# A change to a kernel

A Trainium2 kernel in raw Bass. Each change is traced through the code before it is run; then its result is given, and at the end why.

## The reference

~~~python
import jax, jax.numpy as jnp
from jax import lax
import numpy as np
D_MODEL = 1024
BATCH = 1
SEQ = 1024
DEPTH = 1
N_META = 16
BLOCK = 128
META_PAD = BLOCK - N_META
CONV_CH = 256
CONV_K = 31
POOL_CH = 256
POOL_WINDOWS = (2, 4, 8, 16)
POOL_GROUPS = 4
POOL_GC = POOL_CH // POOL_GROUPS
POOL_OUT = D_MODEL // POOL_GROUPS
ATT_HEADS = 4
HEAD_DIM = 128
ATT_W = ATT_HEADS * HEAD_DIM
N_BRANCH = 3
D_IN = 2 * CONV_CH + POOL_CH + 3 * ATT_W + N_BRANCH * D_MODEL
D_FF = 3 * D_MODEL
FFN_K = 3
EPS = 1e-6
kernel_name = "hybrid_conv_pool_stickbreak_gated"
def rms_norm(x, g):
    x32 = x.astype(jnp.float32)
    y = x32 * lax.rsqrt(jnp.mean(x32 * x32, axis=-1, keepdims=True) + EPS)
    return y.astype(x.dtype) * g
def layer_norm(x, g, b):
    x32 = x.astype(jnp.float32)
    mu = jnp.mean(x32, axis=-1, keepdims=True)
    xc = x32 - mu
    y = xc * lax.rsqrt(jnp.mean(xc * xc, axis=-1, keepdims=True) + EPS)
    return y.astype(x.dtype) * g + b
def causal_dwconv(x, w, b):
    k, c = w.shape
    y = lax.conv_general_dilated(
        x, w[:, None, :].astype(x.dtype), window_strides=(1,), padding=[(k - 1, 0)],
        dimension_numbers=("NWC", "WIO", "NWC"), feature_group_count=c)
    return y + b
def conv_module(u, dw_w, dw_b, ln_g, ln_b, w_out, b_out):
    a, gate = jnp.split(u, 2, axis=-1)
    h = a * jax.nn.sigmoid(gate)
    h = causal_dwconv(h, dw_w, dw_b)
    h = layer_norm(h, ln_g, ln_b)
    h = jax.nn.silu(h)
    return h @ w_out + b_out
def pool_mixer(p, w_grp, scale):
    b, l, _ = p.shape
    p32 = p.astype(jnp.float32)
    csum = jnp.cumsum(p32, axis=1)
    pos = jnp.arange(l, dtype=jnp.float32)[:, None]
    groups = []
    for g, w in enumerate(POOL_WINDOWS):
        sl = slice(g * POOL_GC, (g + 1) * POOL_GC)
        cg = csum[..., sl]
        lag = jnp.pad(cg, ((0, 0), (w, 0), (0, 0)))[:, :l]
        mean = (cg - lag) / jnp.minimum(pos + 1.0, float(w))
        groups.append(mean - p32[..., sl])
    pooled = jnp.stack(groups, axis=2).astype(p.dtype)
    y = jnp.einsum("blgc,gcd->blgd", pooled, w_grp).reshape(b, l, D_MODEL)
    return y * scale
def stick_breaking_attention(q, k, v):
    b, l, h, dh = q.shape
    pad = ((0, 0), (META_PAD, 0), (0, 0), (0, 0))
    qp = jnp.pad(q.astype(jnp.float32) * (HEAD_DIM ** -0.5), pad).transpose(0, 2, 1, 3)
    kp = jnp.pad(k.astype(jnp.float32), pad).transpose(0, 2, 1, 3)
    vp = jnp.pad(v.astype(jnp.float32), pad).transpose(0, 2, 1, 3)
    lp = l + META_PAD
    n_blocks = lp // BLOCK
    tri = jnp.asarray(np.tril(np.ones((BLOCK, BLOCK), np.float32), -1))
    outs = []
    for i in range(n_blocks):
        nk = i + 1
        kl = nk * BLOCK
        qb = qp[:, :, i * BLOCK:(i + 1) * BLOCK]
        z = jnp.einsum("bhqd,bhkd->bhqk", qb, kp[:, :, :kl])
        qpos = i * BLOCK + jnp.arange(BLOCK)
        kpos = jnp.arange(kl)
        valid = (kpos[None, :] < qpos[:, None]) & (kpos[None, :] >= META_PAD)
        log_keep = jnp.where(valid, jax.nn.log_sigmoid(-z), 0.0)
        lk = log_keep.reshape(b, h, BLOCK, nk, BLOCK)
        within = jnp.einsum("bhqnj,js->bhqns", lk, tri)
        blk_sum = jnp.sum(lk, axis=-1)
        blk_tri = jnp.asarray(np.tril(np.ones((nk, nk), np.float32), -1))
        later = jnp.einsum("bhqm,mn->bhqn", blk_sum, blk_tri)
        log_keep_after = (within + later[..., None]).reshape(b, h, BLOCK, kl)
        a = jnp.where(valid, jnp.exp(z + log_keep + log_keep_after), 0.0)
        outs.append(jnp.einsum("bhqk,bhkd->bhqd", a, vp[:, :, :kl]))
    out = jnp.concatenate(outs, axis=2)
    out = out.transpose(0, 2, 1, 3).reshape(b, lp, h * dh)[:, META_PAD:]
    return out.astype(q.dtype)
def gated_conv_mlp(x, w_up, dw_w, dw_b, w_down):
    u = x @ w_up
    u = causal_dwconv(u, dw_w, dw_b)
    gate, val = jnp.split(u, 2, axis=-1)
    return (jax.nn.gelu(gate) * val) @ w_down
def _w(key, shape, fan_in):
    return jax.random.normal(key, shape, jnp.float32) * (fan_in ** -0.5)
def setup_inputs(seed: int = 0) -> dict:
    key = jax.random.key(seed)
    ks = jax.random.split(key, 24)
    L = DEPTH
    return {
        "x": jax.random.normal(ks[0], (BATCH, SEQ, D_MODEL), jnp.float32),
        "meta": jax.random.normal(ks[1], (N_META, D_MODEL), jnp.float32),
        "norm1": 1.0 + 0.02 * jax.random.normal(ks[2], (L, D_MODEL), jnp.float32),
        "w_in": _w(ks[3], (L, D_MODEL, D_IN), D_MODEL),
        "conv_dw_w": _w(ks[4], (L, CONV_K, CONV_CH), CONV_K),
        "conv_dw_b": 0.02 * jax.random.normal(ks[5], (L, CONV_CH), jnp.float32),
        "conv_ln_g": 1.0 + 0.02 * jax.random.normal(ks[6], (L, CONV_CH), jnp.float32),
        "conv_ln_b": 0.02 * jax.random.normal(ks[7], (L, CONV_CH), jnp.float32),
        "w_conv_out": _w(ks[8], (L, CONV_CH, D_MODEL), CONV_CH),
        "b_conv_out": 0.02 * jax.random.normal(ks[9], (L, D_MODEL), jnp.float32),
        "w_pool_grp": _w(ks[10], (L, POOL_GROUPS, POOL_GC, POOL_OUT), POOL_GC),
        "pool_scale": 1.0 + 0.02 * jax.random.normal(ks[11], (L, D_MODEL), jnp.float32),
        "w_attn_out": _w(ks[12], (L, ATT_W, D_MODEL), ATT_W),
        "w_o": _w(ks[13], (L, D_MODEL, D_MODEL), D_MODEL),
        "norm2": 1.0 + 0.02 * jax.random.normal(ks[14], (L, D_MODEL), jnp.float32),
        "w_up": _w(ks[15], (L, D_MODEL, 2 * D_FF), D_MODEL),
        "ffn_dw_w": _w(ks[16], (L, FFN_K, 2 * D_FF), FFN_K),
        "ffn_dw_b": 0.02 * jax.random.normal(ks[17], (L, 2 * D_FF), jnp.float32),
        "w_down": _w(ks[18], (L, D_FF, D_MODEL), D_FF),
        "final_norm": 1.0 + 0.02 * jax.random.normal(ks[19], (D_MODEL,), jnp.float32),
    }
def reference(x, meta, norm1, w_in, conv_dw_w, conv_dw_b, conv_ln_g, conv_ln_b, w_conv_out, b_conv_out,
              w_pool_grp, pool_scale, w_attn_out, w_o, norm2, w_up, ffn_dw_w, ffn_dw_b, w_down, final_norm):
    b = x.shape[0]
    h = jnp.concatenate([jnp.broadcast_to(meta[None].astype(x.dtype), (b, N_META, D_MODEL)), x], axis=1)
    l = h.shape[1]
    splits = [2 * CONV_CH, 2 * CONV_CH + POOL_CH, 2 * CONV_CH + POOL_CH + ATT_W,
              2 * CONV_CH + POOL_CH + 2 * ATT_W, 2 * CONV_CH + POOL_CH + 3 * ATT_W]
    for i in range(DEPTH):
        hn = rms_norm(h, norm1[i])
        proj = hn @ w_in[i]
        u_conv, u_pool, q, k, v, gates = jnp.split(proj, splits, axis=-1)
        y_a = conv_module(u_conv, conv_dw_w[i], conv_dw_b[i], conv_ln_g[i], conv_ln_b[i],
                          w_conv_out[i], b_conv_out[i])
        y_b = pool_mixer(u_pool, w_pool_grp[i], pool_scale[i])
        att = stick_breaking_attention(q.reshape(b, l, ATT_HEADS, HEAD_DIM),
                                       k.reshape(b, l, ATT_HEADS, HEAD_DIM),
                                       v.reshape(b, l, ATT_HEADS, HEAD_DIM))
        y_c = att @ w_attn_out[i]
        g = jax.nn.sigmoid(gates).reshape(b, l, N_BRANCH, D_MODEL)
        mixed = g[:, :, 0] * y_a + g[:, :, 1] * y_b + g[:, :, 2] * y_c
        h = h + mixed @ w_o[i]
        h = h + gated_conv_mlp(rms_norm(h, norm2[i]), w_up[i], ffn_dw_w[i], ffn_dw_b[i], w_down[i])
    return rms_norm(h, final_norm)[:, N_META:]
_drawn_inputs = setup_inputs
def setup_inputs(seed=0):
    import zlib
    import numpy as np
    out = dict(_drawn_inputs(seed))
    spreads = {}
    factors = {'norm1': 3.889,
     'conv_dw_b': 23.767,
     'conv_ln_g': 60.136,
     'conv_ln_b': 64.0,
     'b_conv_out': 46.184,
     'pool_scale': 6.392,
     'norm2': 13.122,
     'ffn_dw_b': 12.816,
     'final_norm': 8.053}
    for name, (base, spread) in spreads.items():
        noise = np.random.default_rng([zlib.crc32(name.encode()), seed]).standard_normal(out[name].shape)
        drawn = base * np.exp(spread * noise) if base else spread * noise
        out[name] = __import__('jax').numpy.asarray(drawn.astype(out[name].dtype))
    for name, factor in factors.items():
        out[name] = (out[name] * factor).astype(out[name].dtype)
    return out
~~~

## The kernel

This version passes the check below. Parts that the changes do not touch are left out, as marked.

~~~python
import concourse.bass as bass
from concourse import mybir
from contextlib import ExitStack
def hybrid_trunk_kernel(nc, x, meta, norm1, w_in, conv_dw_w, conv_dw_b, conv_ln_g, conv_ln_b, w_conv_out,
                        b_conv_out, w_pool_grp, pool_scale, w_attn_out, w_o, norm2, w_up, ffn_dw_w,
                        ffn_dw_b, w_down, final_norm, out):
    f32, f32r = mybir.dt.float32, mybir.dt.float32r
    ALU, ACT = mybir.AluOpType, mybir.ActivationFunctionType
    COPY = ACT.Copy
    P = 128
    SEQ, DM = x.shape[1], x.shape[2]
    NMETA = meta.shape[0]
    T = NMETA + SEQ
    KC = DM // P
    NT = -(-T // P)
    TP = NT * P
    REST = T - (NT - 1) * P
    TAPS, CONV = conv_dw_w.shape[1], conv_dw_w.shape[2]
    CC = CONV // P
    GRPS, GC, GOUT = w_pool_grp.shape[1:]
    POOLC = GRPS * GC
    WINDOWS = (2, 4, 8, 16)
    ATTW = w_attn_out.shape[1]
    DH = P
    HEADS = ATTW // DH
    FF = w_down.shape[1]
    FC = FF // P
    FTAPS = ffn_dw_w.shape[1]
    EPS = 1e-6
    SCALE = float(DH) ** -0.5
# ... lines 31 to 37 stand in the diff
    TILES = [(i, n) for i in range(T // QW) for n in reversed(range((QW * (i + 1) - 2) // P + 1))]
    LAST = [n == 0 for _, n in TILES]
    FIRST = [k == 0 or TILES[k - 1][0] != TILES[k][0] for k in range(len(TILES))]
    MASKED = [P * n + P - 1 >= QW * i for i, n in TILES]
    NS = len(TILES)
    STEPS = NS * HEADS
# ... lines 44 to 51 stand in the diff
    C_CW = C_CB + 3 * CC
    C_FW = C_CW + TAPS * CC
    C_FB = C_FW + FTAPS * 2 * FC
    NCOL = C_FB + 2 * FC
    SLOT_Q0 = 2 * CC
    SLOT_ATT = SLOT_Q0 + 3
    SLOT_MIX = SLOT_ATT + 3 * (HEADS - 1) + POOLC // P
    SLOT_OUT = SLOT_MIX + 4 * KC
    SLOT_FFN = SLOT_OUT + KC
    HALF_SLOTS = 6 + KC // 2
    SLOT_END = SLOT_FFN + 2 * FC + FC // 3 * (KC // 2)
    UNIT_Q0 = NU * SLOT_Q0
    UNIT_ATT = UNIT_Q0 + 3 * NU
# ... lines 65 to 109 left out
    with ctx:
# ... lines 111 to 126 left out
        stat = take("stat", [P, 4 * NT])
# ... lines 128 to 137 left out
        R = base[0]
        U, UP = T * B, TP * B
        assert R + 20 * T * B <= nc.sbuf_usable_end, (R, nc.sbuf_usable_end)
        xn = place("xn", [P, NT, DM], f32, R)
# ... lines 142 to 149 left out
        v_hi = place("v_hi", [P, NT, DH], f32r, R_V)
        v_lo = place("v_lo", [P, NT, DH], f32r, R_V + UP)
# ... lines 152 to 186 left out
        x_again = place("x_again", [P, NT - 1, DM], f32, ATT)
        h2 = place("h2", [P, KC, T], f32, R)
        x_last = place("x_last", [P, DM], f32, R + 8 * U)
# ... lines 190 to 204 left out
        psum = ctx.enter_context(nc.psum_tensor("psum", [P, 8, 512], f32))
        PZ, PU, PO = [3, 4], [5, 6], 7
        def sem(name):
            return ctx.enter_context(nc.semaphore(name))
        x_in = [sem(f"x_in{g}") for g in range(3)]
# ... lines 210 to 215 left out
        ident_set = sem("ident_set")
# ... lines 217 to 233 left out
        hn_done = sem("hn_done")
        w_hi_done = sem("w_hi_done")
        w_lo_done = sem("w_lo_done")
        unit_done = sem("unit_done")
        act_freed = sem("act_freed")
        dve_freed = sem("dve_freed")
# ... lines 240 to 300 left out
        def unit_bank(j):
            return j % NU
        @block.sync
        def _(sp_eng):
            e = sp_eng
            def load(n, src, dst, again=0):
                if not (isinstance(n, int) and n < 2):
                    e.wait_ge(w_lo_done, n - 1)
                e.dma_start(dst, src).then_inc(raw_in[again], 16)
            def at_col(value):
                if isinstance(value, int):
                    return value
                return e.snap(value)
            def w_tile(w, col, width=P):
                return w[0].rearrange("(k p) n -> p k n", p=P)[:, :, bass.ds(col, width)]
            def full(s):
                return raw[s][:, :, :]
            first = NMETA
# ... lines 319 to 329 stand in the diff
                load(2 * c + 1, w_tile(w_in, CONV + c * P), full(1), 1)
            for j, col in enumerate((COL_V, COL_K, COL_Q)):
                n = SLOT_Q0 + j
                load(n, w_tile(w_in, col), full(n % 2), n % 2)
            for h in range(HEADS):
                cs = [c + (h + 1) * DH for c in (COL_V, COL_K, COL_Q)] if h < HEADS - 1 else \
                     [COL_POOL + c * P for c in range(POOLC // P)]
                for j, col in enumerate(cs):
                    n = slot_att(h, j)
                    load(n, w_tile(w_in, col), full(n % 2), n % 2)
            def load_gate(c, br):
                col = at_col(c * P + (COL_GATE + br * DM))
                e.wait_ge(w_lo_done, c * 4 + (SLOT_MIX + br - 1))
# ... lines 343 to 357 left out
            e.wait_ge(unit_done, UNIT_OUT)
# ... lines 359 to 361 left out
            e.dma_start(x_again[:, 1:NT - 1, :],
                        x[0, a:a + (NT - 2) * P, :].rearrange("(i p) d -> p i d", p=P)).then_inc(x_again_in, 16)
            e.dma_start(x_last[0:REST, :], x[0, SEQ - REST:SEQ, :]).then_inc(x_again_in, 16)
# ... lines 365 to 391 left out
                e.wait_ge(stored[s], 16 * len(range(s, SEQ // P, 3)))
        @block.gpsimd
        def _(e):
            def split_lo(n):
                s = n % 2
                e.wait_ge(w_hi_done, n + 1)
                e.tensor_tensor(wl[s][:, :, :], raw[s][:, :, :], wh[s][:, :, :].bitcast(f32), ALU.subtract)\
                    .then_inc(w_lo_done, 1)
            def split_lo_at(s, n, tiles=KC):
                e.wait_ge(w_hi_done, n + 1)
                e.tensor_tensor(wl[s][:, 0:tiles, :], raw[s][:, 0:tiles, :], wh[s][:, 0:tiles, :].bitcast(f32),
                                ALU.subtract).then_inc(w_lo_done, 1)
# ... lines 404 to 410 stand in the diff
            e.wait_ge(masks32_set, 1)
            e.affine_select(out=mask32[:, 0, :], in_=mask32[:, 0, :], compare_op=ALU.is_ge, fill=0.0, base=0,
                            pattern=[[-1, P]], channel_multiplier=1).then_inc(masks32_set, 1)
            e.affine_select(out=mask32[:, 1, :], in_=mask32[:, 1, :], compare_op=ALU.is_gt, fill=0.0, base=0,
                            pattern=[[1, P]], channel_multiplier=-1).then_inc(masks32_set, 1)
            e.memset(glu[:, :, 0:TAPS - 1], 0.0).then_inc(glu_pad_set, 1)
            e.iota(inv_cnt[:, :, :], pattern=[[0, CC], [1, LEFT]], base=1, channel_multiplier=0,
                   allow_small_or_imprecise_dtypes=True).then_inc(cnt_set, 1)
            split_lo(0)
            split_lo(1)
            e.wait_ge(xt_done, KC * len(GROUPS))
            for s in range(2):
# ... lines 423 to 435 left out
            def lo_pieces(t):
                for n, piece in split_pieces(t, 2, len(PIECES)):
# ... lines 438 to 441 left out
                    if piece == len(PIECES) - 1:
                        ins.then_inc(w_lo_done, 1)
# ... lines 444 to 488 left out
        def _(e):
            raw_count = [0, 0]
            def split_hi(n, tiles=KC, dmas=1):
                s = n % 2
                raw_count[s] += 16 * dmas
                e.wait_ge(raw_in[s], raw_count[s])
                if n >= 2:
                    e.wait_ge(unit_done, slot_left(n - 2))
                e.activation(wh[s][:, 0:tiles, :], raw[s][:, 0:tiles, :], COPY).then_inc(w_hi_done, 1)
            def split_hi_at(s, left, raw_value, tiles=KC):
                e.wait_ge(raw_in[s], raw_value)
                e.wait_ge(unit_done, left)
                e.activation(wh[s][:, 0:tiles, :], raw[s][:, 0:tiles, :], COPY).then_inc(w_hi_done, 1)
            def rows_in(slot, at, count, src):
                e.dma_start(rows[at:at + count, slot, :], src).then_inc(params_in, 16)
            n_params = 0
            for at, p in ((C_N1, norm1), (C_N2, norm2), (C_BC, b_conv_out), (C_PS, pool_scale)):
                rows_in(0, at, KC, p[0].rearrange("(k p) -> k p", p=P))
                n_params += 1
            for at, p in ((C_CB, conv_dw_b), (C_LG, conv_ln_g), (C_LB, conv_ln_b)):
                rows_in(0, at, CC, p[0].rearrange("(k p) -> k p", p=P))
                n_params += 1
            rows_in(0, C_CW, TAPS * CC, conv_dw_w[0].rearrange("t (k p) -> (t k) p", p=P))
            fw = ffn_dw_w[0].rearrange("t (k p) -> (t k) p", p=P)
            rows_in(1, 0, P, fw[0:P, :])
# ... lines 514 to 520 stand in the diff
                        e.wait_ge(cols_set, 1)
                    e.wait_ge(xt_done, n + 1)
                    e.activation(hn_hi[:, k, c0:c0 + cn], psum[:, 3 + n % 4, 0:cn], COPY,
# ... lines 524 to 539 stand in the diff
            split_hi(1)
            for g in range(3):
                if g < 2:
                    token_stats(g + 1)
                hn_hi_group(g)
# ... lines 545 to 556 stand in the diff
                e.wait_ge(unit_done, u + 1)
                e.activation(dst[:, t0:t0 + tw], psum[:, unit_bank(u), 0:tw], COPY, scale=scale)\
                    .then_inc(evac_hi, 1)
            seen_masks = [0]
            def log_of(t):
                b_ = soft[t % 2]
                e.wait_ge(z_copied, t + 1)
                if MASKED[t % NS]:
                    seen_masks[0] += 1
                    e.wait_ge(z_masked, seen_masks[0])
                if t >= 2:
                    e.wait_ge(sp_done, t - 1)
# ... lines 569 to 573 left out
            def copy_z(t):
# ... lines 575 to 577 left out
                e.activation(zs[t % 3][:, :], psum[:, PZ[t % 2], 0:QW], COPY).then_inc(z_copied, 1)
            for j in range(2):
# ... lines 580 to 582 left out
                split_hi(SLOT_Q0 + j + 2)
# ... lines 584 to 589 left out
            def v_hi_group(h, g):
                u = unit_att(h) + g
                i0, ni = VGROUPS[g]
                e.wait_ge(unit_done, u + 1)
                e.activation(v_hi[:, i0:i0 + ni, :],
                             psum[:, unit_bank(u), 0:ni * P].rearrange("p (n d) -> p n d", d=DH), COPY)\
                    .then_inc(evac_hi, 1)
            def hi_pieces(t):
                for n, piece in split_pieces(t, 0, 2):
                    s, half = n % 2, KC // 2
                    if piece == 0:
                        raw_count[s] += 16
                        e.wait_ge(raw_in[s], raw_count[s])
                        e.wait_ge(unit_done, slot_left(n - 2))
# ... lines 604 to 609 left out
            split_hi(SLOT_Q0 + 4)
# ... lines 611 to 636 left out
            def gate_evac(c, j):
                t0, tw = THIRD[j % NU]
                u = c * (6 * NU) + (UNIT_MIX + j)
                e.wait_ge(unit_done, u + 1)
                e.activation(gate[:, j // NU, t0:t0 + tw], psum[:, unit_bank(j), 0:tw], ACT.Sigmoid)\
                    .then_inc(act_freed, 1)
            def splits_mix(c, which):
# ... lines 644 to 646 left out
                if which == 1:
                    e.wait_ge(raw_in[1], c * 48 + (RAW_MIX[1] + 32))
                    e.wait_ge(unit_done, left)
# ... lines 650 to 658 left out
            def load_branch_tiles(c):
                e.wait_ge(w_lo_done, c * 4 + (SLOT_MIX + 2))
# ... lines 661 to 665 left out
            for tt, (t0, tw) in enumerate(THIRD):
# ... lines 667 to 671 left out
            for tt, (t0, tw) in enumerate(THIRD):
                e.wait_ge(var_done, tt + 1)
                e.activation(std_cv[:, t0:t0 + tw], psum[:, (PU[1], PO, PZ[0])[tt], 0:tw], ACT.Sqrt,
# ... lines 675 to 699 left out
            e.wait_ge(unit_done, UNIT_OUT)
            for tt, (t0, tw) in enumerate(THIRD):
                e.wait_ge(mix_done, NU * (KC - 1) + tt + 1)
                for k in range(0, KC, KC // 2):
                    e.activation(mix_hi[:, k:k + KC // 2, t0:t0 + tw], mixed[:, k:k + KC // 2, t0:t0 + tw], COPY)\
                        .then_inc(mix_hi_done, 1)
            raw_count[0] = RAW_MIX[0] + 32 * KC
            raw_count[1] = RAW_MIX[1] + 48 * KC
            order = [(m, tt) for tt in range(NU) for m in range(2)]
            def h2_copy(i, m, tt):
                t0, tw = THIRD[tt]
                e.wait_ge(unit_done, UNIT_OUT + i + 1)
                if i == 0:
# ... lines 713 to 719 stand in the diff
                        e.wait_ge(ssum_done, m - 1)
                    dst = sq_sum if m == 0 else sq_h
                    e.activation(dst[:, c0:c0 + cn], h2[:, m, c0:c0 + cn], ACT.Square).then_inc(sqh_done, 1)
            for i, (m, tt) in enumerate(order):
                h2_copy(i, m, tt)
            split_hi(SLOT_OUT + 2)
            split_hi(SLOT_OUT + 3)
            for m in range(2, KC):
                for tt in range(NU):
                    h2_copy(NU * m + tt, m, tt)
                split_hi(SLOT_OUT + m + 2)
                if m == 2:
# ... lines 732 to 738 stand in the diff
                for k in range(KC):
                    n = q * KC + k
                    e.wait_ge(scaled_done, n + 1)
                    e.activation(hn_hi[:, k, c0:c0 + cn], scaled[n % 2][:, 0:cn], COPY,
                                 scale=cols[:, C_N2 + k:C_N2 + k + 1]).then_inc(hn2_hi_done, 1)
            RAW_FFN = list(raw_count)
            def up_tile(ch, e6, which, u):
                j = ch + which * FC
                tile_n = 2 * ch + which
                if not isinstance(ch, int) or tile_n >= 2:
                    e.wait_ge(conv_done, tile_n - 1)
                if (not isinstance(ch, int) or ch >= 2) and which == 0:
# ... lines 751 to 754 left out
                for tt, (t0, tw) in enumerate(THIRD):
                    e.wait_ge(unit_done, u + (tt + 1))
# ... lines 757 to 766 left out
            def half_body(it6, half, chunks, total_it, last=False):
# ... lines 768 to 778 left out
                for m in range(KC // 2):
# ... lines 780 to 782 left out
                    tiles = 6 if s + 2 < count else KC
                    split_hi_at(s % 2, u0 + (2 * NU * chunks + 2 * NU * (m + 1)), r0[s % 2] + 16 * (s // 2 + 1), tiles)
# ... lines 785 to 794 left out
            def std_out(i):
                e.wait_ge(mso_done, i + 1)
                e.activation(stat[:, NT + i:NT + i + 1], stat[:, NT + i:NT + i + 1], ACT.Sqrt).then_inc(stdo_done, 1)
            for i in range(SEQ // P):
                e.wait_ge(ht_done, i + 1)
                if i >= 2:
                    e.wait_ge(sso_done, i - 1)
                e.activation(sq_out[i % 2][:, :].rearrange("p (a n) -> p a n", a=2), psum[:, 2 * (i % 4):2 * (i % 4) + 2, :],
                             ACT.Square, accum_out=stat[:, i:i + 1]).then_inc(sso_done, 1)
                if i >= 1:
                    std_out(i - 1)
            std_out(SEQ // P - 1)
        @block.vector
        def _(e):
            e.wait_ge(masks32_set, 3)
            e.tensor_copy(neg_tri[:, :], mask32[:, 0, :]).then_inc(masks_set, 1)
            e.tensor_copy(neg_rest[:, :], mask32[:, 1, :]).then_inc(masks_set, 1)
            e.wait_ge(cols_t, 3)
# ... lines 813 to 830 stand in the diff
                    e.scalar_tensor_tensor(out=hn_lo[:, k, c0:c0 + cn], in0=psum[:, 3 + n % 4, 0:cn],
                                           scalar=cols[:, C_N1 + k:C_N1 + k + 1],
                                           in1=hn_hi[:, k, c0:c0 + cn].bitcast(f32),
                                           op0=ALU.mult, op1=ALU.subtract).then_inc(hn_done, 1)
            norm_group(0)
            for g in range(3):
                if g < 2:
                    norm_group(g + 1)
                hn_lo_group(g)
            def glu_third(c, tt):
                t0, tw = THIRD[tt]
                n = NU * c + tt
                e.wait_ge(sig_done, n + 1)
                e.tensor_tensor(glu[:, c, TAPS - 1 + t0:TAPS - 1 + t0 + tw], psum[:, unit_bank(2 * n), 0:tw],
                                sig[n % 2][:, 0:tw], ALU.mult).then_inc(dve_freed, 2)
            def conv_tap(i):
# ... lines 847 to 850 left out
                if tap == 0:
                    e.wait_ge(dve_freed, 2 * NU * (c + 1))
# ... lines 853 to 873 left out
            def qk_lo(u, dst, hi, tt, scale):
                t0, tw = THIRD[tt]
                hi_seen[0] += 1
                e.wait_ge(evac_hi, hi_seen[0])
                e.scalar_tensor_tensor(out=dst[:, t0:t0 + tw], in0=psum[:, unit_bank(u), 0:tw], scalar=scale,
                                       in1=hi[:, t0:t0 + tw].bitcast(f32), op0=ALU.mult, op1=ALU.subtract)\
                    .then_inc(dve_freed, 1)
            def copy_unit(u, dst):
                e.wait_ge(unit_done, u + 1)
                e.tensor_copy(dst, psum[:, unit_bank(u), 0:dst.shape[-1]]).then_inc(dve_freed, 1)
# ... lines 884 to 895 left out
            for j in range(3):
                for tt, (t0, tw) in enumerate(THIRD):
# ... lines 898 to 906 left out
            def v_lo_group(h, g):
                u = unit_att(h) + g
                i0, ni = VGROUPS[g]
                hi_seen[0] += 1
                e.wait_ge(evac_hi, hi_seen[0])
                e.tensor_tensor(v_lo[:, i0:i0 + ni, :],
                                psum[:, unit_bank(u), 0:ni * P].rearrange("p (n d) -> p n d", d=DH),
                                v_hi[:, i0:i0 + ni, :].bitcast(f32), ALU.subtract).then_inc(dve_freed, 1)
            v_lo_group(0, 0)
            v_lo_group(0, 1)
            for h in range(HEADS):
                for idx in range(NS):
# ... lines 919 to 933 left out
                    for f in fill_ended(h, idx):
                        u = unit_att(h) + NU + f
                        t0, tw = THIRD[f % NU]
# ... lines 937 to 957 left out
            for tt, (t0, tw) in enumerate(THIRD):
                e.wait_ge(mu_done, tt + 1)
                for cc in range(CC):
                    e.scalar_tensor_tensor(out=cv[:, cc, t0:t0 + tw], in0=psum[:, (PZ[0], PZ[1], PU[0])[tt], 0:tw],
# ... lines 962 to 999 left out
            for tt, (t0, tw) in enumerate(THIRD):
# ... lines 1001 to 1009 left out
            def mix_chunk(c):
                bc = cols[:, bass.ds(c + C_BC, 1)]
                ps = cols[:, bass.ds(c + C_PS, 1)]
                for tt, (t0, tw) in enumerate(THIRD):
# ... lines 1014 to 1017 left out
                    e.wait_ge(unit_done, u + 1)
                    e.tensor_tensor(g2, psum[:, 0, 0:tw], g2, ALU.mult).then_inc(dve_freed, 1)
                    e.wait_ge(unit_done, u + 2)
                    e.scalar_tensor_tensor(out=g1, in0=psum[:, 1, 0:tw], scalar=ps, in1=g1,
                                           op0=ALU.mult, op1=ALU.mult).then_inc(dve_freed, 1)
                    e.wait_ge(dve_freed, c * (3 * NU) + (DVE_MIX + 3 * tt + 2))
                    e.tensor_tensor(g1, g1, g2, ALU.add).then_inc(mix_chain, 1)
                    e.wait_ge(unit_done, u + 3)
                    e.scalar_tensor_tensor(out=g0, in0=psum[:, 2, 0:tw], scalar=bc, in1=g0,
                                           op0=ALU.add, op1=ALU.mult).then_inc(dve_freed, 1)
                    e.wait_ge(dve_freed, c * (3 * NU) + (DVE_MIX + 3 * tt + 3))
                    e.wait_ge(mix_chain, c * NU + (tt + 1))
                    e.tensor_tensor(mixed[:, bass.ds(c, 1), t0:t0 + tw].rearrange("p a n -> p (a n)"), g0, g1, ALU.add)\
                        .then_inc(mix_done, 1)
            with e.Fori(0, KC) as c:
                mix_chunk(c)
            for tt, (t0, tw) in enumerate(THIRD):
                for b_, k in enumerate(range(0, KC, KC // 2)):
                    e.wait_ge(mix_hi_done, 2 * tt + b_ + 1)
                    e.tensor_tensor(mix_lo[:, k:k + KC // 2, t0:t0 + tw], mixed[:, k:k + KC // 2, t0:t0 + tw],
# ... lines 1038 to 1044 stand in the diff
                    e.tensor_tensor(h2[:, m, c0:c0 + cn], h2[:, m, c0:c0 + cn], psum[:, PZ[0] + n % 5, 0:cn], ALU.add)\
                        .then_inc(res_done, 1)
                if m >= 2:
                    mm = m - 1
                    e.wait_ge(sqh_done, mm + 1)
# ... lines 1050 to 1062 stand in the diff
                def lo_of(n):
                    k = n % KC
                    e.wait_ge(hn2_hi_done, n + 1)
                    e.scalar_tensor_tensor(out=hn_lo[:, k, c0:c0 + cn], in0=scaled[n % 2][:, 0:cn],
                                           scalar=cols[:, C_N2 + k:C_N2 + k + 1],
                                           in1=hn_hi[:, k, c0:c0 + cn].bitcast(f32),
                                           op0=ALU.mult, op1=ALU.subtract).then_inc(hn2_done, 1)
                for k in range(KC):
                    n = q * KC + k
                    if n >= 2:
                        e.wait_ge(hn2_done, n - 1)
                    e.tensor_tensor(scaled[n % 2][:, 0:cn], h2[:, k, c0:c0 + cn], rstd2[:, c0:c0 + cn], ALU.mult)\
# ... lines 1075 to 1103 left out
            def down(u, m):
                for tt, (t0, tw) in enumerate(THIRD):
                    e.wait_ge(unit_done, u + (NU * m + tt + 1))
                    e.tensor_tensor(h2[:, m, t0:t0 + tw], h2[:, m, t0:t0 + tw], psum[:, NU * (m % 2) + tt, 0:tw],
                                    ALU.add).then_inc(dve_freed, 1)
# ... lines 1109 to 1133 left out
            def finish(i):
                e.wait_ge(stdo_done, i + 1)
                e.reciprocal(stat[:, NT + i:NT + i + 1], stat[:, NT + i:NT + i + 1]).then_inc(rstdo_done, 1)
# ... lines 1137 to 1141 left out
                e.scalar_tensor_tensor(out=y_out[i % 3][:, :].rearrange("p (a n) -> p a n", a=2),
                                       in0=psum[:, 2 * (i % 4):2 * (i % 4) + 2, :], scalar=stat[:, NT + i:NT + i + 1],
                                       in1=final_g[:, :].rearrange("p (a n) -> p a n", a=2),
                                       op0=ALU.mult, op1=ALU.mult).then_inc(y_done, 1)
            for i in range(SEQ // P):
                e.wait_ge(sso_done, i + 1)
                e.tensor_scalar(stat[:, NT + i:NT + i + 1], stat[:, i:i + 1], 1.0 / DM, EPS, ALU.mult, ALU.add)\
# ... lines 1149 to 1153 left out
        def _(e):
            def passes(dst, w_pair, r_pair, start, stop):
                (a_h, a_l), (r_h, r_l) = w_pair, r_pair
                e.matmul(dst, a_h, r_h, start=start, stop=False)
                e.matmul(dst, a_h, r_l, start=False, stop=False)
                return e.matmul(dst, a_l, r_h, start=False, stop=stop)
            def tiles(s, ks, rhs, tt, bank, j0=0, ks_rhs=None):
                t0, tw = THIRD[tt]
                for k in ks:
                    last = passes(psum[:, bank, 0:tw], (wh[s][:, k, :], wl[s][:, k, :]),
                                  (rhs[0][:, k, t0:t0 + tw], rhs[1][:, k, t0:t0 + tw]),
                                  start=k == 0, stop=k == KC - 1)
# ... lines 1166 to 1178 stand in the diff
                    if n >= 4:
                        e.wait_ge(hn_done, n - 3)
                    for i in range(i0, i0 + ni):
                        r = P if i < NT - 1 else REST
# ... lines 1183 to 1200 stand in the diff
                    e.wait_ge(w_lo_done, SLOT_Q0 + j + 1)
                e.wait_ge(dve_freed, u - NU + 1)
                last = tiles((SLOT_Q0 + j) % 2, range(KC), hn, tt, unit_bank(u))
                last.then_inc(unit_done, 1)
            for j in range(2):
                for tt in range(NU):
                    head0_unit(j, tt)
            def scores(t):
                h, (i, n) = t // NS, TILES[t % NS]
                p_ = h % 2
                if t >= 2:
                    e.wait_ge(z_copied, t - 1)
                if t % NS == 0:
                    e.wait_ge(dve_freed, UNIT_Q0 + 2 * NU + 1 if h == 0 else unit_att(h))
                    e.wait_ge(kv_pads_set, 5)
                ks, qs = slice(n * P, (n + 1) * P), slice(i * QW, (i + 1) * QW)
                passes(psum[:, PZ[t % 2], 0:QW], (k_hi[p_][:, ks], k_lo[p_][:, ks]), (q_hi[p_][:, qs], q_lo[p_][:, qs]),
                       True, True).then_inc(z_done, 1)
            def weigh(t):
# ... lines 1220 to 1225 left out
                if t % NS == 0:
                    e.wait_ge(dve_freed, unit_att(t // NS) + NU)
                passes(psum[:, PO, 0:QW], (v_hi[:, n, :], v_lo[:, n, :]), (a_hi[t % 2][:, :], a_lo[t % 2][:, :]),
                       FIRST[t % NS], LAST[t % NS]).then_inc(o_mm, 1)
            def v_transposes(h, g):
                u = unit_att(h) + g
                i0, ni = VGROUPS[g]
                e.wait_ge(dve_freed, u - NU + 1)
                for i in range(i0, i0 + ni):
                    last = e.transpose(psum[:, unit_bank(u), (i - i0) * P:(i - i0 + 1) * P], vt[:, i * P:(i + 1) * P],
                                       ident[:, :])
                last.then_inc(unit_done, 1)
            def filler(h, idx):
                for n in range(fill_bound(h, idx), fill_bound(h, idx + 1)):
                    f, k = divmod(n, KC)
                    u, slot = unit_att(h) + NU + f, slot_att(h, f // NU)
                    if k == 0:
                        if f % NU == 0:
                            e.wait_ge(w_lo_done, slot + 1)
                        e.wait_ge(dve_freed, u - NU + 1)
                    last = tiles(slot % 2, [k], hn, f % NU, unit_bank(u))
                    if k == KC - 1:
                        last.then_inc(unit_done, 1)
# ... lines 1249 to 1281 left out
            def freed_in_mix(c, j):
                if j < NU or j >= 4 * NU:
                    e.wait_ge(dve_freed, c * (3 * NU) + (DVE_MIX + (j - NU + 1 if j < NU else j - 4 * NU + 1)))
                else:
                    e.wait_ge(act_freed, c * (3 * NU) + (j - NU + 1))
            def gate_unit(c, br, tt):
                n = c * 4 + (SLOT_MIX + br)
                j = NU * br + tt
                if tt == 0:
                    e.wait_ge(w_lo_done, n + 1)
                freed_in_mix(c, j)
                last = tiles(br % 2, range(KC), hn, tt, unit_bank(j))
                last.then_inc(unit_done, 1)
            def branch_units(c, first):
                n = c * 4 + (SLOT_MIX + 3)
                e.wait_ge(w_lo_done, n + 1)
                for tt, (t0, tw) in enumerate(THIRD):
# ... lines 1299 to 1304 left out
                    last.then_inc(unit_done, 1)
# ... lines 1306 to 1309 left out
                    last.then_inc(unit_done, 1)
# ... lines 1311 to 1314 left out
                    last.then_inc(unit_done, 1)
            e.wait_ge(conv_chain, 2 * TAPS * CC)
            for tt, (t0, tw) in enumerate(THIRD):
                for cc in range(CC):
                    last = e.matmul(psum[:, (PZ[0], PZ[1], PU[0])[tt], 0:tw], ones[:, :], cv[:, cc, t0:t0 + tw],
                                    start=cc == 0, stop=cc == CC - 1)
                last.then_inc(mu_done, 1)
            for tt, (t0, tw) in enumerate(THIRD):
# ... lines 1323 to 1326 left out
                for cc in range(CC):
                    last = e.matmul(psum[:, (PU[1], PO, PZ[0])[tt], 0:tw], ones[:, :], sq_cv[:, cc, 0:tw],
# ... lines 1329 to 1341 left out
            def out_unit(i, m, tt):
# ... lines 1343 to 1346 left out
                if i < NU:
                    e.wait_ge(dve_freed, DVE_FFN - NU + i + 1)
                else:
                    e.wait_ge(act_freed, ACT_OUT + i - NU + 1)
                e.wait_ge(w_lo_done, n + 1)
                last = tiles(m % 2, range(KC), (mix_hi, mix_lo), tt, unit_bank(i))
                last.then_inc(unit_done, 1)
            def x_transposes(m):
                for g, (i0, ni) in enumerate(GROUPS):
                    n = NU * m + g
                    if n >= 5:
                        e.wait_ge(res_done, n - 4)
                    for i in range(i0, i0 + ni):
                        if i < NT - 1:
                            last = e.transpose(psum[:, PZ[0] + n % 5, (i - i0) * P:(i - i0 + 1) * P],
                                               x_again[:, i, m * P:(m + 1) * P], ident[:, :])
                        else:
                            last = e.transpose(psum[:, PZ[0] + n % 5, 0:REST], x_last[0:REST, m * P:(m + 1) * P],
                                               ident[0:REST, 0:REST])
                    last.then_inc(xt2_done, 1)
            i = 0
            for tt in range(NU):
                for m in range(2):
                    out_unit(i, m, tt)
                    i += 1
            e.wait_ge(x_again_in, 64)
            x_transposes(0)
            x_transposes(1)
            for m in range(2, KC):
                for tt in range(NU):
# ... lines 1377 to 1383 stand in the diff
                    .then_inc(ss2_done, 1)
            def up_tile(n, s, ups, downs):
                e.wait_ge(w_lo_done, n + s + 1)
                for tt in range(NU):
                    if s < 2:
                        e.wait_ge(dve_freed, downs + (NU * (s - 2) + tt + 1))
                    else:
                        e.wait_ge(act_freed, ups + (NU * (s - 2) + tt + 1))
                    last = tiles(s % 2, range(KC), hn, tt, NU * (s % 2) + tt)
                    last.then_inc(unit_done, 1)
            def half_body(it, half, chunks):
                n0 = it * (2 * HALF_SLOTS) + (SLOT_FFN + 2 + half * HALF_SLOTS)
# ... lines 1396 to 1400 left out
                for m in range(KC):
                    s = (m // 2) % 2
                    if m % 2 == 0:
                        e.wait_ge(w_lo_done, n0 + (2 * chunks + m // 2 + 1))
                    for tt, (t0, tw) in enumerate(THIRD):
                        if m < 2:
                            e.wait_ge(act_freed, ups + (NU * (2 * chunks - 2 + m) + tt + 1))
                        else:
                            e.wait_ge(dve_freed, dns + (NU * (m - 2) + tt + 1))
# ... lines 1410 to 1414 left out
                        last.then_inc(unit_done, 1)
            for which in range(2):
                n = SLOT_FFN + which
                e.wait_ge(w_lo_done, n + 1)
                for tt in range(NU):
# ... lines 1420 to 1423 left out
                    last = tiles(which, range(KC), hn, tt, NU * which + tt)
                    last.then_inc(unit_done, 1)
# ... lines 1426 to 1430 left out
            e.wait_ge(dve_freed, DVE_FFN + HALF_DOWN * (FC // 3))
# ... lines 1432 to 1457 left out
~~~

## The check

Each version is built for the chip and then run in the instruction-level simulator with its race detector on. The run must end, and the outputs must be finite and agree with the reference within bounds. A version can fail by a data race, a semaphore race, a deadlock, NaN or inf, wrong values, a read of memory that it has not written, or a refusal by the build. The simulator fills memory that was never written with NaN and refuses most reads of bytes that still belong to an earlier tile.

## Change 1, to the kernel above

~~~diff
--- before.py
+++ after.py
@@ -31,7 +31,8 @@
     COL_POOL = 2 * CONV
     COL_Q = COL_POOL + POOLC
     COL_K, COL_V, COL_GATE = COL_Q + ATTW, COL_Q + 2 * ATTW, COL_Q + 3 * ATTW
-    THIRD = [(0, 352), (352, 344), (696, 344)]
+    GROUPS = [(i, 3) for i in range(0, NT, 3)]
+    THIRD = [(i * P, min(ni * P, T - i * P)) for i, ni in GROUPS]
     NU = len(THIRD)
     TW = THIRD[0][1]
     QW = T // 4
@@ -44,8 +45,6 @@
     MASKED_Z = -1e30
     FILL_STEPS = NS - 3
     VGROUPS = [(i, 3) for i in reversed(range(0, NT, 3))]
-    GROUPS = [(0, 4), (4, 4), (8, 1)]
-    SPAN = [(0, 512), (512, 512), (1024, T - 1024)]
     C_N1, C_N2, C_BC, C_PS = 0, KC, 2 * KC, 3 * KC
     C_CB = 4 * KC
     C_LG, C_LB = C_CB + CC, C_CB + 2 * CC
@@ -319,11 +318,13 @@
             e.dma_start(xn[0:first, 0, :], meta).then_inc(x_in[0], 16)
             e.dma_start(xn[first:P, 0, :], x[0, 0:P - first, :]).then_inc(x_in[0], 16)
             a = P - first
-            e.dma_start(xn[:, 1:4, :], x[0, a:a + 3 * P, :].rearrange("(i p) d -> p i d", p=P)).then_inc(x_in[0], 16)
+            e.dma_start(xn[:, 1:3, :], x[0, a:a + 2 * P, :].rearrange("(i p) d -> p i d", p=P)).then_inc(x_in[0], 16)
             load(0, w_tile(w_in, 0), full(0), 0)
             load(1, w_tile(w_in, CONV), full(1), 1)
-            b = a + 3 * P
-            e.dma_start(xn[:, 4:8, :], x[0, b:b + 4 * P, :].rearrange("(i p) d -> p i d", p=P)).then_inc(x_in[1], 16)
+            for g in (1, 2):
+                b, n_whole = a + (3 * g - 1) * P, min(3, NT - 1 - 3 * g)
+                e.dma_start(xn[:, 3 * g:3 * g + n_whole, :],
+                            x[0, b:b + n_whole * P, :].rearrange("(i p) d -> p i d", p=P)).then_inc(x_in[g], 16)
             e.dma_start(xn[0:REST, NT - 1, :], x[0, SEQ - REST:SEQ, :]).then_inc(x_in[2], 16)
             for c in range(1, CC):
                 load(2 * c, w_tile(w_in, c * P), full(0), 0)
@@ -404,7 +405,8 @@
             e.memset(ident[:, :], 0.0).then_inc(ident_set, 1)
             e.memset(ones[:, :], 1.0).then_inc(ident_set, 1)
             e.memset(eps[:, :], EPS).then_inc(ident_set, 1)
-            e.wait_ge(ident_set, 3)
+            e.memset(stat[:, :], 1.0).then_inc(ident_set, 1)
+            e.wait_ge(ident_set, 4)
             e.affine_select(out=ident[:, :], in_=ident[:, :], compare_op=ALU.not_equal, fill=1.0, base=0,
                             pattern=[[-1, P]], channel_multiplier=1).then_inc(ident_set, 1)
             e.memset(mask32[:, :, :], -1.0).then_inc(masks32_set, 1)
@@ -514,7 +516,7 @@
             rows_in(2, 0, FTAPS * 2 * FC - P, fw[P:FTAPS * 2 * FC, :])
             rows_in(2, FTAPS * 2 * FC - P, 2 * FC, ffn_dw_b[0].rearrange("(k p) -> k p", p=P))
             def hn_hi_group(g):
-                c0, cn = SPAN[g]
+                c0, cn = THIRD[g]
                 for k in range(KC):
                     n = g * KC + k
                     if n == 0:
@@ -524,16 +526,17 @@
                                  scale=cols[:, C_N1 + k:C_N1 + k + 1]).then_inc(hn_hi_done, 1)
             def token_stats(g):
                 i0, ni = GROUPS[g]
-                e.wait_ge(x_in[g], (48, 16, 16)[g])
+                e.wait_ge(x_in[g], (48, 16, 32)[g])
                 for i in range(i0, i0 + ni):
                     r = P if i < NT - 1 else REST
+                    if i == 0:
+                        e.wait_ge(ident_set, 4)
                     if i >= 2:
                         e.wait_ge(x_ss, i - 1)
                     e.activation(junk[i % 2][0:r, :], xn[0:r, i, :], ACT.Square, accum_out=stat[0:r, i:i + 1])\
                         .then_inc(x_ss, 1)
-                r = P if i0 < NT - 1 else REST
                 e.wait_ge(x_ms, g + 1)
-                e.activation(stat[0:r, NT + i0:NT + i0 + ni], stat[0:r, NT + i0:NT + i0 + ni], ACT.Sqrt)\
+                e.activation(stat[:, NT + i0:NT + i0 + ni], stat[:, NT + i0:NT + i0 + ni], ACT.Sqrt)\
                     .then_inc(x_std, 1)
             token_stats(0)
             split_hi(0)
@@ -545,12 +548,13 @@
             for c in range(CC):
                 for tt, (t0, tw) in enumerate(THIRD):
                     n = NU * c + tt
+                    if tt == NU - 1:
+                        split_hi(2 * c + 2)
                     e.wait_ge(unit_done, 2 * n + 2)
                     if n >= 2:
                         e.wait_ge(dve_freed, 2 * (n - 1))
                     e.activation(sig[n % 2][:, 0:tw], psum[:, unit_bank(2 * n + 1), 0:tw], ACT.Sigmoid)\
                         .then_inc(sig_done, 1)
-                split_hi(2 * c + 2)
                 split_hi(2 * c + 3)
             def qk_hi(u, dst, tt, scale):
                 t0, tw = THIRD[tt]
@@ -713,7 +717,7 @@
                     e.wait_ge(mix_split, 2 * NU)
                 e.activation(h2[:, m, t0:t0 + tw], psum[:, unit_bank(i), 0:tw], COPY).then_inc(act_freed, 1)
             def square_h(m):
-                spans = [(0, T)] if m < KC - 1 else SPAN
+                spans = [(0, T)] if m < KC - 1 else THIRD
                 for q, (c0, cn) in enumerate(spans):
                     e.wait_ge(res_done, NU * m + (NU if m < KC - 1 else q + 1))
                     if m >= 2 and q == 0:
@@ -732,7 +736,7 @@
                     square_h(0)
                 square_h(m - 1)
             square_h(KC - 1)
-            for q, (c0, cn) in enumerate(SPAN):
+            for q, (c0, cn) in enumerate(THIRD):
                 e.wait_ge(ss2_done, q + 1)
                 e.activation(rstd2[:, c0:c0 + cn], psum[:, PZ[0] + q, 0:cn], ACT.Sqrt, scale=1.0 / DM,
                              bias=eps[:, :]).then_inc(std2_done, 1)
@@ -813,18 +817,18 @@
             e.tensor_copy(cols[:, :], psum[:, PO, 0:NCOL]).then_inc(cols_set, 1)
             def norm_group(g):
                 i0, ni = GROUPS[g]
-                r = P if i0 < NT - 1 else REST
-                s_in, s_out = stat[0:r, i0:i0 + ni], stat[0:r, NT + i0:NT + i0 + ni]
+                s_in, s_out = stat[:, i0:i0 + ni], stat[:, NT + i0:NT + i0 + ni]
                 e.wait_ge(x_ss, i0 + ni)
                 e.tensor_scalar(s_out, s_in, 1.0 / DM, EPS, ALU.mult, ALU.add).then_inc(x_ms, 1)
                 e.wait_ge(x_std, g + 1)
                 e.reciprocal(s_out, s_out).then_inc(x_rstd, 1)
                 e.wait_ge(x_rstd, g + 1)
                 for i in range(i0, i0 + ni):
+                    r = P if i < NT - 1 else REST
                     e.tensor_scalar(xn[0:r, i, :], xn[0:r, i, :], stat[0:r, NT + i:NT + i + 1], None, ALU.mult)\
                         .then_inc(xn_done, 1)
             def hn_lo_group(g):
-                c0, cn = SPAN[g]
+                c0, cn = THIRD[g]
                 for k in range(KC):
                     n = g * KC + k
                     e.wait_ge(hn_hi_done, n + 1)
@@ -1038,7 +1042,7 @@
                                     mix_hi[:, k:k + KC // 2, t0:t0 + tw].bitcast(f32), ALU.subtract)\
                         .then_inc(mix_split, 1)
             for m in range(KC):
-                for g, (c0, cn) in enumerate(SPAN):
+                for g, (c0, cn) in enumerate(THIRD):
                     n = NU * m + g
                     e.wait_ge(xt2_done, n + 1)
                     e.wait_ge(act_freed, ACT_OUT + (2 * NU if m < 2 else NU * (m + 1)))
@@ -1050,13 +1054,13 @@
                     if mm >= 2:
                         e.wait_ge(ssum_done, mm - 1)
                     e.tensor_tensor(sq_sum[:, :], sq_sum[:, :], sq_h[:, :], ALU.add).then_inc(ssum_done, 1)
-            for q, (c0, cn) in enumerate(SPAN):
+            for q, (c0, cn) in enumerate(THIRD):
                 e.wait_ge(sqh_done, KC - 1 + q + 1)
                 if q == 0:
                     e.wait_ge(ssum_done, KC - 2)
                 e.tensor_tensor(sq_sum[:, c0:c0 + cn], sq_sum[:, c0:c0 + cn], sq_h[:, c0:c0 + cn], ALU.add)\
                     .then_inc(ssum_done, 1)
-            for q, (c0, cn) in enumerate(SPAN):
+            for q, (c0, cn) in enumerate(THIRD):
                 e.wait_ge(std2_done, q + 1)
                 e.reciprocal(rstd2[:, c0:c0 + cn], rstd2[:, c0:c0 + cn]).then_inc(rstd2_done, 1)
                 e.wait_ge(rstd2_done, q + 1)
@@ -1166,13 +1170,14 @@
                 return last
             hn = (hn_hi, hn_lo)
             e.wait_ge(params_in, 16 * 11)
-            e.wait_ge(ident_set, 4)
+            e.wait_ge(ident_set, 5)
             at = 0
             for slot, count in ((0, C_FW), (1, P), (2, NCOL - C_FW - P)):
                 e.transpose(psum[:, PO, at:at + count], rows[0:count, slot, :], ident[0:count, 0:count])\
                     .then_inc(cols_t, 1)
                 at += count
-            for g, (i0, ni) in enumerate(GROUPS):
+            def xn_transposes(g):
+                i0, ni = GROUPS[g]
                 e.wait_ge(xn_done, i0 + ni)
                 for k in range(KC):
                     n = g * KC + k
@@ -1183,18 +1188,26 @@
                         last = e.transpose(psum[:, 3 + n % 4, (i - i0) * P:(i - i0) * P + r],
                                            xn[0:r, i, k * P:(k + 1) * P], ident[0:r, 0:r])
                     last.then_inc(xt_done, 1)
-            for c in range(CC):
+            def conv_units(c, tt):
+                if c == 0:
+                    e.wait_ge(hn_done, KC * (tt + 1))
+                for s in range(2):
+                    u = 2 * NU * c + 2 * tt + s
+                    if tt == 0:
+                        e.wait_ge(w_lo_done, 2 * c + s + 1)
+                    if u >= NU:
+                        e.wait_ge(dve_freed, u - NU + 1)
+                    last = tiles(s, range(KC), hn, tt, unit_bank(u))
+                    last.then_inc(unit_done, 1)
+            xn_transposes(0)
+            xn_transposes(1)
+            conv_units(0, 0)
+            xn_transposes(2)
+            for tt in range(1, NU):
+                conv_units(0, tt)
+            for c in range(1, CC):
                 for tt in range(NU):
-                    if c == 0:
-                        e.wait_ge(hn_done, KC * (tt + 1))
-                    for s in range(2):
-                        u = 2 * NU * c + 2 * tt + s
-                        if tt == 0:
-                            e.wait_ge(w_lo_done, 2 * c + s + 1)
-                        if u >= NU:
-                            e.wait_ge(dve_freed, u - NU + 1)
-                        last = tiles(s, range(KC), hn, tt, unit_bank(u))
-                        last.then_inc(unit_done, 1)
+                    conv_units(c, tt)
             def head0_unit(j, tt):
                 u = UNIT_Q0 + NU * j + tt
                 if tt == 0:
@@ -1377,7 +1390,7 @@
                     out_unit(i, m, tt)
                     i += 1
                 x_transposes(m)
-            for q, (c0, cn) in enumerate(SPAN):
+            for q, (c0, cn) in enumerate(THIRD):
                 e.wait_ge(ssum_done, KC - 2 + q + 1)
                 e.wait_ge(res_done, NU * KC)
                 e.matmul(psum[:, PZ[0] + q, 0:cn], ones[:, :], sq_sum[:, c0:c0 + cn], start=True, stop=True)\
~~~

### Trace

1. The diff in order.
 - THIRD becomes 128-aligned groups, and GROUPS moves up beside it.
 - The old GROUPS and SPAN go.
 - SP loads xn per group, on x_in[0..2].
 - GpSimd gains a memset of stat, and the ident_set waits shift.
 - ACT `hn_hi_group` and `token_stats` use the new spans and full-height stat.
 - ACT `split_hi(2c+2)` moves before the last sigmoid of each c.
 - `square_h` and the std2 loop use THIRD.
 - DVE `norm_group`, `hn_lo_group`, the residual loop, the ssum loop and the rstd2 loop follow.
 - PE waits ident_set 5, and its transposes and conv units are split into functions and interleaved.
 - The PE ss2 loop uses THIRD.

2. Numbers: T = 1040, P = 128, NT = 9, REST = 16, KC = 8. GROUPS = [(0,3),(3,3),(6,3)]. THIRD = [(0,384),(384,384),(768,272)], since min(384, 1040-768) = 272. The sum is 1040, NU = 3, and TW goes from 352 to 384. A unit is at most 384 fp32, inside one 512-column bank, as the Trainium skill's PSUM page requires. Both names are defined before their uses, because NT and T stand above. No printed use of SPAN survives.

3. Loads. a = 112.
 - Group 0: meta, 112 rows of x, then tiles 1 and 2. That is three DMAs, 48.
 - g=1: b = 112 + 2·128 = 368, n_whole = min(3,5) = 3. Tile 3 begins at token 384, x row 368, which matches. It adds 16.
 - g=2: b = 112 + 5·128 = 752, n_whole = min(3,2) = 2, for tiles 6 and 7. The REST DMA adds another 16, giving 32.

 The waits `(48, 16, 32)[g]` are the full totals, so no partial count of two DMAs in flight can meet them.

4. stat: does the full-height read meet unwritten bytes? Column 8 gets its sum only on partitions 0..15. `e.memset(stat[:, :], 1.0)` fills the rest. ACT waits ident_set 4 at i == 0, and exactly four memsets raise it to 4; the affine_select that makes 5 comes after GpSimd's own wait for 4. All later ACT writes follow on the same queue. DVE first touches stat after x_ss 3, which the ACT writes raise, so the memset is ordered for DVE too. In rows 16..127 of column 8 the value stays finite: 1/1024 + EPS, then its root, then its reciprocal. The scaling uses `stat[0:r, ...]` only. PE's wait of 5 covers the finished identity.

5. Is a cycle made among ACT, DVE and PE at the start?
 - ACT: stats(0), split 0, split 1, stats(1), hi(0), stats(2), hi(1), hi(2).
 - DVE: norm(0), norm(1), lo(0), norm(2), lo(1), lo(2).
 - PE: tr(0), tr(1), conv(0,0), tr(2), conv(0,1), conv(0,2).

 tr(0), n=4 needs hn_done 1, from lo(0). That comes after norm(1), which needs stats(1), ahead of hi(0) on ACT. tr(1), n=15 needs hn_done 12, so lo(1), so norm(2), so stats(2), which needs x_in[2] and x_ms 3. conv(0,0) needs hn_done 8 and w_lo_done 1 and 2. GpSimd runs split_lo(0) and split_lo(1) before its wait for xt_done 24, so the interleaving does not trap it. tr(2), n=16 needs hn_done 13 and xn_done 9, neither of which depends on a conv unit. The order can be run to the end.

6. Banks at the start. Transposes use 3 + n%4, banks 3..6; conv u=0 and u=1 use banks 0 and 1. The column transposes use bank 7. Reuse of a transpose bank waits hn_done n-3, raised by the DVE read that itself follows the ACT read through hn_hi_done. Group 2 writes columns 0..127, 128..255 and 256..271, and the readers take cn = 272, so each read column is written.

7. Could early conv units let something overwrite xn before tr(2) has read it? Sigmoids on ACT stand after hi(2), whose waits need xt_done 24. The printed `glu_third` needs sig_done. GpSimd still waits `KC * len(GROUPS)` = 24. xn is therefore fully read before those writers start.

8. The moved split_hi. For c=0, split_hi(2) waits raw_in[0] 32 and `slot_left(0)`, then overwrites wh[0]. The definition of slot_left is left out; the last unit with slot 0 is u=4, and at most u=5 is needed for the pair. Does u=4 or u=5 need sigmoid n=2? u=4 waits dve_freed 2, met by glu(0,0). u=5 waits 3, met by glu(0,1), which needs sigmoid n=1, already issued. So the moved wait clears before sigmoid 2. Load 2 needs w_lo_done 1, met by split_lo(0). For c=1, split_hi(4) needs u up to 10, whose dve_freed wait is 8; glu n=3 raises it to 8, before the last sigmoid. Load 4 needs w_lo_done 3, hence split_lo(2), after the already issued split_hi(2). GpSimd's lines 423 to 435 are left out, but moving the split earlier removes no producer they had.

9. wl[0] reuse: split_lo(2) waits w_hi_done 3, raised after that same unit wait. The order is kept.

10. Attention with moved boundaries. `scores` for head 0 waits dve_freed UNIT_Q0 + 7: all of V and K, and Q third 0. QW = 260.
 - i=0 reads q 0..259, inside 0..383.
 - i=1 reads 260..519, thirds 0 and 1, the same units as with 352.
 - i=2 reads 520..779, thirds 1 and 2, as with 696.
 - i=3 reads 780..1039, third 2.

 No tile needs a later unit than before. v_transposes waits at least UNIT_Q0 + 7 at g=0, which covers all three V copies.

11. Residual and norm 2. x_transposes(m) uses GROUPS: group 2 reads x_again tiles 6 and 7, plus x_last. Its bank reuse wait, res_done n-4, is unchanged. The residual add waits act_freed for all thirds of m. In square_h the last m waits res_done 21 + q + 1 = 22, 23, 24 and squares the third just added. ssum, ss2 (banks 3..5), std2 and rstd2 walk the same three spans in order. `scaled` held 512 columns before and now needs 384.

12. Space. TW rises by 32 floats, 128 bytes a row; the TW-sized buffers are allocated on left-out lines, so the total and their placements cannot be formed. The printed bound is the `R + 20 * T * B` assertion. The growth is small per buffer, and nothing printed shows an overlap.

13. Forecast: no cycle, missing writer or short count is found. The riskiest new access is the 128-partition read of stat column 8, closed by `e.memset(stat[:, :], 1.0)` with `e.wait_ge(ident_set, 4)` on ACT. The remaining doubt is the unseen sizing by TW. The version is expected to pass.

Verdict before the run: it passes the check (chance of passing: 82 in 100).

### Result

The version gave wrong values.

~~~text
output 0 (1, 1024, 1024): relative error 6.695e-02 (under 2e-2 is asked for); farthest at (0, 1012, 30): 4.601142406463623 for -25.507400512695312
~~~

## Trying a fix

The message reports wrong values; the farthest element is output row 1012, which is token 1028, or row 4 of the last 16-row tile. In `x_transposes`, the change puts tile 8 third in group (6, 3), but the `else` branch still writes `x_last` to `0:REST`, right only when tile 8 stood alone. Tile 6 first fills columns 0..127; tile 8 then overwrites columns 0..15, and columns 256..271 keep older bank contents. The residual add reads all 272 columns, so tokens 768..783 receive the inputs of tokens 1024..1039, and the latter receive stale values. `GROUPS` set this off; step 11 checked the tiles but not this destination. The repair must place tile 8 at `(i - i0) * P`, as `xn_transposes` already does; the other printed group consumers need no such change.

~~~diff
--- before.py
+++ after.py
@@ -1375,5 +1375,6 @@
                                                x_again[:, i, m * P:(m + 1) * P], ident[:, :])
                         else:
-                            last = e.transpose(psum[:, PZ[0] + n % 5, 0:REST], x_last[0:REST, m * P:(m + 1) * P],
+                            last = e.transpose(psum[:, PZ[0] + n % 5, (i - i0) * P:(i - i0) * P + REST],
+                                               x_last[0:REST, m * P:(m + 1) * P],
                                                ident[0:REST, 0:REST])
                     last.then_inc(xt2_done, 1)
~~~

Tile 8 now lands in columns 256..271, so the three transposes fill exactly the 272 columns that the residual add reads, and tile 6 keeps columns 0..15. The bank, the waits and the increments stay as they were, and 272 columns fit in 512. The remaining risk is a second wrong value behind this one, in left-out code that uses `THIRD` or `GROUPS`, or an overlap from the larger `TW`; the patch should pass. Chance of passing: 93 in 100.

The patched version passed the check.

The run confirms that the new destination, which follows the group, removes the wrong values; the patched version was not run on a chip. The patch cures the fault: it changes only the columns that tile 8 is written to, adds no wait and gives up nothing of the change. The printed loops over `GROUPS` show no other place to mend. The failing run's message names one wrong element, at token 1028; which other tokens were wrong was not measured.

## Why change 1 failed

The rule comes from the code: the transposes must write the same columns of the bank that the vector add reads. A chip would be harmed too: by the Trainium skill's PSUM page, PE writes land in issue order and unwritten bytes keep their old data (not run).

The trace in hindsight. Step 11 went wrong. It says "group 2 reads x_again tiles 6 and 7, plus x_last" and checks the sources and the bank reuse wait, but not the destination of the third transpose. It did not compare `0:REST` in the `else` branch with the group offset that the branch above it follows.

The function is printed in the kernel and lies outside the diff. Putting i = 8 and i0 = 6 into it shows the mismatch at once.

Step 6 made this check for the other transposes, whose destination `(i - i0) * P:(i - i0) * P + r` does follow the group, and step 11 did not repeat it. Step 13's finding of no fault falls with step 11; its doubt about the sizing by TW was not what the run reported. The bank reuse wait and the `res_done` counts in step 11 hold.

To carry over. When a change regroups tiles, put the new (i0, ni) into every loop over that list, unedited ones included, and compare each destination slice with the columns its reader takes. A literal start of 0 may hold only while the short last tile is alone in its group.
